# A change to a kernel

A Trainium2 kernel in Tile. Each change is traced through the code before it is run; then its result is given, and at the end why.

## The inputs

From the reference program:

~~~python
D_MODEL = 2048
BATCH = 1
SEQ = 512
DEPTH = 1
CHUNK = 64
LEFT_CHUNKS = 8
BAND = LEFT_CHUNKS + 1
MIX_WIDTH = D_MODEL
ATTN_WIDTH = MIX_WIDTH // 2
POOL_WIDTH = MIX_WIDTH - ATTN_WIDTH
HEAD_DIM = 128
N_HEADS = ATTN_WIDTH // HEAD_DIM
REL_CLIP = 128
POOL_WINDOWS = (2, 4, 8, 16)
N_POOL_GROUPS = len(POOL_WINDOWS)
POOL_GROUP = POOL_WIDTH // N_POOL_GROUPS
IN_WIDTH = 3 * ATTN_WIDTH + POOL_WIDTH
D_FF = 5632
CONV_WIDTH = 3
NORM_EPS = 1e-6
kernel_name = "hybrid_chunked_attn_multiscale_pool_convffn"
_drawn_inputs = setup_inputs
def setup_inputs(seed: int = 0) -> dict:
    key = jax.random.key(seed)
    ks = jax.random.split(key, 16)
    f32 = jnp.float32
    nrm = lambda k, shape, s: jax.random.normal(k, shape, f32) * s
    gain = lambda k, n: 1.0 + 0.02 * jax.random.normal(k, (DEPTH, n), f32)
    return {
        "x": nrm(ks[0], (BATCH, SEQ, D_MODEL), 1.0),
        "pre_mix_g": gain(ks[1], D_MODEL),
        "w_in": nrm(ks[2], (DEPTH, D_MODEL, IN_WIDTH), D_MODEL ** -0.5),
        "rel_bias": nrm(ks[3], (DEPTH, N_HEADS, 2 * REL_CLIP + 1), 0.1),
        "pool_w": nrm(ks[4], (DEPTH, N_POOL_GROUPS, POOL_GROUP, POOL_GROUP), POOL_GROUP ** -0.5),
        "pool_scale": gain(ks[5], POOL_WIDTH),
        "w_o": nrm(ks[6], (DEPTH, MIX_WIDTH, D_MODEL), MIX_WIDTH ** -0.5),
        "post_mix_g": gain(ks[7], D_MODEL),
        "pre_ffn_g": gain(ks[8], D_MODEL),
        "w_up": nrm(ks[9], (DEPTH, D_MODEL, 2 * D_FF), D_MODEL ** -0.5),
        "conv_w": nrm(ks[10], (DEPTH, CONV_WIDTH, 2 * D_FF), CONV_WIDTH ** -0.5),
        "conv_b": nrm(ks[11], (DEPTH, 2 * D_FF), 0.01),
        "w_down": nrm(ks[12], (DEPTH, D_FF, D_MODEL), D_FF ** -0.5),
        "post_ffn_g": gain(ks[13], D_MODEL),
    }
def setup_inputs(seed=0):
    import zlib
    import numpy as np
    out = dict(_drawn_inputs(seed))
    spreads = {}
    factors = {'pre_mix_g': 3.249,
     'rel_bias': 5.425,
     'pool_scale': 3.342,
     'post_mix_g': 3.428,
     'pre_ffn_g': 3.434,
     'conv_b': 6.831,
     'post_ffn_g': 4.813}
    for name, (base, spread) in spreads.items():
        noise = np.random.default_rng([zlib.crc32(name.encode()), seed]).standard_normal(out[name].shape)
        drawn = base * np.exp(spread * noise) if base else spread * noise
        out[name] = __import__('jax').numpy.asarray(drawn.astype(out[name].dtype))
    for name, factor in factors.items():
        out[name] = (out[name] * factor).astype(out[name].dtype)
    return out
~~~

## The kernel

This version passes the check below. Parts that the changes do not touch are left out, as marked.

~~~python
import math
from contextlib import ExitStack
import concourse.bass as bass
import concourse.tile as tile
from concourse import mybir
from concourse._compat import with_exitstack
from concourse.masks import make_identity
F32 = mybir.dt.float32
F32R = mybir.dt.float32r
AF = mybir.ActivationFunctionType
ALU = mybir.AluOpType
AX = mybir.AxisListType
P = 128
S = 512
D = 2048
NT = S // P
KD = D // P
CHUNK = 64
HEADS = 8
DH = 128
ATTN = HEADS * DH
WINDOWS = (2, 4, 8, 16)
F = 5632
KF = F // P
EPS = 1e-6
WARM = 9
NU = KF // 2
EARLY = 5
PAIRED = EARLY - 1
CU = 4
AHEAD = 3
T = S // 2
SCALE = 1.0 / math.sqrt(DH)
PAD = 16
V_PREMIX = 0
V_POSTMIX = V_PREMIX + KD
V_PREFFN = V_POSTMIX + KD
V_PSCALE = V_PREFFN + KD
V_CONV = V_PSCALE + 8
V_ALL = V_CONV + 4 * 2 * KF
def f32(ap):
    return ap.bitcast(F32)
def rows(w, r0, c0, a, b):
    return w[r0:r0 + a * P, c0:c0 + b].rearrange("(a p) c -> p a c", p=P)
class Weights:
    def __init__(self, specs, load, ahead):
        self.specs, self.load, self.ahead, self.tiles, self.used = specs, load, ahead, [], 0
    def prefetch(self, n=None):
        upto = min(len(self.specs), self.used + (self.ahead if n is None else n))
        while len(self.tiles) < upto:
            self.tiles.append(self.load(*self.specs[len(self.tiles)]))
    def get(self, name, ahead=None):
        assert self.specs[self.used][0] == name, (self.specs[self.used][0], name)
        self.used += 1
        self.prefetch(0)
        self.prefetch(ahead)
        tile_, self.tiles[self.used - 1] = self.tiles[self.used - 1], None
        return tile_
@with_exitstack
def encoder_layer(ctx: ExitStack, tc: tile.TileContext, x, xT, vecs, rel, post_mix, post_ffn,
# ... lines 61 to 63 left out
    const = ctx.enter_context(tc.tile_pool(name="const", bufs=1))
    phase = ctx.enter_context(ExitStack())
    big = phase.enter_context(tc.tile_pool(name="big", bufs=1))
    mixing = ctx.enter_context(ExitStack())
    acc = mixing.enter_context(tc.tile_pool(name="acc", bufs=1))
    psum = ctx.enter_context(tc.tile_pool(name="psum", bufs=1, space=bass.MemoryType.PSUM))
    singles = ctx.enter_context(ExitStack())
    def upper(name, stack):
        return stack.enter_context(tc.tile_pool(name=name, bufs=1, space=bass.MemoryType.PSUM, reuse_waits="tile"))
    upper_pool = upper("psb", singles)
    dram = ctx.enter_context(tc.tile_pool(name="dram", bufs=1, space=bass.MemoryType.DRAM))
    cycle = list(range(8))
    def bank(name, at=None):
        if at is None:
            at = cycle.pop(0)
            cycle.append(at)
        pool = psum if at < 2 else upper_pool
        return pool.tile([P, 512], F32, tag=f"ps{at}", bufs=1, name=name)
    def acc8(name, which, dt=F32):
        return acc.tile([P, 2048], dt, tag="acc" + which, bufs=2, name=name)
    def raw4(name):
        return big.tile([P, 1024], F32, tag="raw", bufs=6, name=name)
    def w4(name):
        return big.tile([P, 1024], F32R, tag="w4", bufs=8, name=name)
    vec = const.tile([P, V_ALL], F32, name="vec")
    nc.sync.dma_start(vec[:, :V_CONV], vecs[:, :V_CONV])
    ident = const.tile([P, P], F32, name="ident")
    make_identity(nc, ident)
    ones = const.tile([P, 1], F32, name="ones")
    nc.vector.memset(ones, 1.0)
    early = const.tile([P, P], F32, name="early")
    nc.vector.memset(early, 0.0)
    table = const.tile([P, 1], F32, name="table")
    nc.scalar.activation(table, ones, AF.Copy)
    mhalf = const.tile([P, NT], F32, name="mhalf")
    nc.vector.memset(mhalf, -0.5)
    idle = bank("idle")
    for _ in range(WARM):
        nc.tensor.matmul(idle[:, :P], early, early, start=True, stop=True)
    def col(v, i):
        return vec[:, v + i:v + i + 1]
    def split(hi, lo, src, scale=None):
        if scale is None:
            rounded = nc.scalar.activation(hi, src, AF.Copy)
            nc.vector.tensor_sub(lo, src, f32(hi))
        else:
            rounded = nc.scalar.activation(hi, src, AF.Copy, scale=scale)
            nc.vector.scalar_tensor_tensor(lo, src, scale, f32(hi), op0=ALU.mult, op1=ALU.subtract)
        split.last = rounded.ins
        return rounded.ins
    def load_w(name, src, a, b, ring=w4):
        n = a * b
        raw, hi, lo = raw4(name + "r"), ring(name + "h"), ring(name + "l")
        load_w.last = nc.sync.dma_start(raw[:, :n].rearrange("p (a b) -> p a b", a=a), src).ins
        split(hi[:, :n], lo[:, :n], raw[:, :n])
        return tuple(v[:, :n].rearrange("p (a b) -> p a b", a=a) for v in (hi, lo))
    def mm3(ps, l, r, first, last):
        nc.tensor.matmul(ps, l[0], r[0], start=first, stop=False)
        nc.tensor.matmul(ps, l[0], r[1], start=False, stop=False)
        nc.tensor.matmul(ps, l[1], r[0], start=False, stop=last)
    def whole(name):
        return big.tile([P, 8 * S], F32R, tag="hT", bufs=4, name=name)
    def hT4(name, shape):
        return whole(name).rearrange("p (s a b) -> p s a b", s=2, a=shape)
    def factor8(v, a):
        return v.rearrange("p (a s b) -> p s a b", s=2, a=a)
    def blk(hT, kb, sl=slice(None)):
        return tuple(hT[kb // 4][:, part, kb % 4, sl] for part in range(2))
    def part(w, *idx):
        return tuple(v[(slice(None),) + idx] for v in w)
    def token_sums(ps, squares):
        for t in range(NT):
            nc.tensor.matmul(ps[:, t:t + 1], squares[:, t * P:(t + 1) * P], ones, start=True, stop=True)
    def rstd(r, ssq):
        nc.vector.tensor_scalar(r, ssq, 1.0 / D, EPS, op0=ALU.mult, op1=ALU.add)
        wo_sums.mark = nc.gpsimd.tensor_tensor(r, r, mhalf[:, :r.shape[-1]], op=ALU.pow).ins
    def spread(ps, r):
        for t in range(NT):
            nc.tensor.transpose(ps[:, t * P:(t + 1) * P], r[:, t:t + 1].to_broadcast([P, P]), ident)
    def halves(name, w, c0, a, b):
        n = KD // a
        return [(f"{name}_{i}", rows(w, i * a * P, c0, a, b), a, b) for i in range(n)]
    def head_cols(what, h):
        return {"q": 0, "k": ATTN, "u": 3 * ATTN}[what] + h * P
    def qk_specs(h):
        return halves(f"q{h}", w_in, head_cols("q", h), 8, P), halves(f"k{h}", w_in, head_cols("k", h), 8, P)
    def v_specs(i):
        return halves(f"v{i}", w_in, 2 * ATTN + i * 512, 2, 512)
    def pm_spec(g):
        return [(f"pm{g}", pool_w[g].rearrange("(a p) c -> p a c", p=P), 2, 256)]
# ... lines 154 to 164 left out
    def wo_quarter(m, kh):
        return w_o[kh * ATTN:(kh + 1) * ATTN, m * ATTN:(m + 1) * ATTN]
    wo_sum = {i: dram.tile([ATTN, ATTN], F32, name=f"wo_sum{i}") for i in (5, 7, 6, 3)}
    wo_factor = {1: wo_quarter(0, 0), 2: wo_quarter(0, 1), 4: wo_quarter(1, 1), **wo_sum}
    WO_ORDER = 1, 2, 6, 7, 4, 5, 3
# ... lines 170 to 173 left out
    def wo_sums():
        def piece(src, r):
            return src[r * 256:(r + 1) * 256, :]
        steps = [(5, wo_quarter(1, 1), 0), (7, wo_quarter(0, 0), 0), (5, wo_quarter(1, 0), 1), (7, wo_quarter(1, 0), 1),
                 (6, wo_sum[5], 0), (6, wo_quarter(0, 0), 1), (3, wo_sum[6], 0), (3, wo_quarter(0, 1), 1)]
        for n, src, add in steps:
            for r in range(4):
                if add:
                    with tc.issue_after(wo_sums.mark):
                        nc.gpsimd.dma_start(piece(wo_sum[n], r), piece(src, r), accum_op=ALU.add)
                else:
                    with tc.issue_after(load_w.last):
                        nc.sync.dma_start(piece(wo_sum[n], r), piece(src, r))
                yield
    summing = wo_sums()
    weights = Weights(specs, load_w, 4)
    R = const.tile([P, S], F32, name="R")
    rt = const.tile([P, NT], F32, name="rt")
    const.tile([P, 40], F32, name="place")
    xt = [acc8(f"xT{i}", "AABB"[i]).rearrange("p (a b) -> p a b", a=4) for i in range(4)]
    hT = [hT4(f"hT{i}", 4) for i in range(4)]
    first = {}
    for s in [s for pair in zip(*qk_specs(0)) for s in pair]:
        first[s[0]] = raw4(s[0] + "r"), w4(s[0] + "h"), w4(s[0] + "l")
    ps0 = {what: bank(what + "0") for what in "qk"}
    chunks = {0: 1, 1: 3, 4: 4, 8: 4, 12: 4}
# ... lines 200 to 219 left out
    def mix(kb):
        return mixT[kb // 4][:, kb % 4, :]
    with tc.tile_pool(name="p1", bufs=2, reuse_waits="tile") as p1:
        def t512(tag, dt=F32, bufs=2):
            return p1.tile([P, S], dt, tag=tag, bufs=bufs, name=tag)
# ... lines 225 to 234 left out
        recip = p1.tile([P, len(WINDOWS), PAD], F32, name="recip", bufs=1)
# ... lines 236 to 239 left out
        pth = p1.tile([P, 1408], F32R, tag="pth", bufs=1, name="pth")
        ptl = p1.tile([P, 1408], F32R, tag="ptl", bufs=1, name="ptl")
        PT_AT, PT_Q = (0, 512, 896, 1152), (0, P, 2 * P, 2 * P)
# ... lines 243 to 247 left out
        def keep(what, h, ps):
            f = t512("tmp")
            nc.vector.tensor_mul(f, ps, R)
            hi, lo = t512(what + "h", F32R), t512(what + "l", F32R)
            split(hi, lo, f)
            state[what, h] = hi, lo
        def project(name, between=None):
            ps = bank(name)
            next(summing, None)
            for i in range(2):
                if i and between:
                    between()
                w = weights.get(f"{name}_{i}")
                for j in range(8):
                    kb = 8 * i + j
                    mm3(ps, part(w, j), blk(hT, kb), kb == 0, kb == KD - 1)
            return ps
        def head(what, h):
            keep(what, h, project(f"{what}{h}"))
# ... lines 267 to 279 left out
        def v_keep(i, ps):
            vh, vl = (acc8(f"v{p}{i}", "B", F32R).rearrange("p (a b) -> p a b", a=NT) for p in "hl")
            for t in range(NT):
                split(vh[:, t, :], vl[:, t, :], ps[t], rt[:, t:t + 1])
            state["v"] = vh, vl
        def load_bias(h):
            state["bias", h] = t512("bias", bufs=1)
            nc.sync.dma_start(state["bias", h], rel[h])
        def scores(h):
# ... lines 289 to 295 left out
            for t in range(NT):
# ... lines 297 to 301 left out
                nm = p1.tile([P, 1], F32, tag="st", bufs=16, name="nm")
                nc.vector.tensor_reduce(nm, s[:, :n], axis=AX.X, op=ALU.max, negate=True)
                sm = p1.tile([P, 1], F32, tag="st", bufs=16, name="sm")
                nc.scalar.activation(s[:, :n], s[:, :n], AF.Exp, bias=nm, accum_out=sm)
                rs = p1.tile([P, 1], F32, tag="st", bufs=16, name="rs")
# ... lines 307 to 311 left out
        def turn(h):
            probs = [state.pop(("p", h, t)) for t in range(NT)]
            pts = [bank(f"pt{h}_{k}") for k in range(3)]
            pts = [pts[0], pts[1][:, P:], pts[2][:, 2 * P:], pts[1][:, :P]]
            for k in (0, 1, 3, 2):
                for t in range(k, NT):
                    nc.tensor.transpose(pts[k][:, (t - k) * P:(t - k + 1) * P],
                                        probs[t][:, k * P:(k + 1) * P], ident)
            for k in range(NT):
                n, at = S - k * P, PT_AT[k] + k * P - PT_Q[k]
                split(pth[:, at:at + n], ptl[:, at:at + n], pts[k])
        def values(h):
            ps = bank(f"a{h}")
            d = slice((h % 4) * DH, (h % 4 + 1) * DH)
            for k in range(NT):
                sl = slice(PT_AT[k], PT_AT[k] + S - PT_Q[k])
                mm3(ps[:, PT_Q[k]:], part(state["v"], k, d), (pth[:, sl], ptl[:, sl]), k == 0, k == NT - 1)
            nc.scalar.activation(mix(h), ps, AF.Copy)
        def pool_proj(g, j):
            pool_keep(g, j, project(f"u{2 * g + j}"))
        def pool_keep(g, j, ps):
            w = WINDOWS[g]
            u = p1.tile([P, PAD + S], F32, tag="u", bufs=2, name="u")
# ... lines 335 to 337 left out
            while step < w:
                nxt = p1.tile([P, PAD + S], F32, tag="us", bufs=2, name="us")
# ... lines 340 to 343 left out
            edge = p1.tile([P, PAD], F32, tag="uf", bufs=2, name="uf")
# ... lines 345 to 353 left out
        def pool_mix(g, keep_):
            w = weights.get(f"pm{g}")
            d = [state.pop(("pool", g, a)) for a in range(2)]
            for j in range(2):
                ps = bank(f"pm{g}_{j}", 4 + j if g == 3 else None)
                for a in range(2):
                    mm3(ps, part(w, a, slice(j * P, (j + 1) * P)), d[a], a == 0, a == 1)
                keep_(HEADS + 2 * g + j, ps, col(V_PSCALE, 2 * g + j))
        def keep_mix(kb, ps, scale):
            nc.scalar.activation(mix(kb), ps, AF.Copy, scale=scale)
# ... lines 364 to 367 left out
        def spread1():
            spread(psr, rt)
            nc.vector.tensor_copy(R, psr)
        load_bias(0)
        q1 = project("q1", spread1)
# ... lines 373 to 397 left out
        def quarter(k, t, k0, n):
            kb = 8 * k + k0
            return mixT[kb // 4][:, kb % 4:kb % 4 + n, t * T:(t + 1) * T]
        first_h = [t512("s", F32R, bufs=4) for _ in range(4)]
        first_l = [z[:, a * S:(a + 1) * S] for z in (pth, ptl) for a in range(2)]
        def first_factor(kb, tb):
            at = kb % 2 * T + tb * P
            return tuple(v[kb // 2][:, at:at + P] for v in (first_h, first_l))
# ... lines 406 to 408 left out
        def difference(k0, n):
            b11, b12 = quarter(0, 0, k0, n), quarter(0, 1, k0, n)
            nc.vector.tensor_sub(b11, b11, b12)
        GROUPS = (0, 4), (4, 2), (6, 2)
# ... lines 413 to 421 left out
        for _ in summing:
            pass
        def eight(name, v=None):
            v = factor8(whole(name) if v is None else v, 8)
            return [v[:, :, :4, :], v[:, :, 4:, :]]
        wo_f = {i: eight(f"mf{i}") for i in (2, 6, 5, 3)}
        def put(f, k0, n, v):
            hi, lo = (f[k0 // 4][:, half, k0 % 4:k0 % 4 + n, :] for half in range(2))
            split(hi, lo, v)
        def mf(i, k0, n, v):
            put(wo_f[i], k0, n, v)
        def at(f, kb, sl=slice(None)):
            return tuple(f[kb // 4][:, half, kb % 4, sl] for half in range(2))
        def second(k0, n):
            mf(2, k0, n, quarter(1, 0, k0, n))
        def others(k0, n):
            b11, b12, b21, b22 = (quarter(k, t, k0, n) for k, t in ((0, 0), (0, 1), (1, 0), (1, 1)))
            mf(3, k0, n, b22)
            nc.vector.tensor_sub(b12, b22, b12)
            nc.vector.scalar_tensor_tensor(b22, b11, -1.0, b22, op0=ALU.mult, op1=ALU.subtract)
            mf(6, k0, n, b22)
            mf(5, k0, n, b11)
            nc.vector.scalar_tensor_tensor(b21, b22, -1.0, b21, op0=ALU.mult, op1=ALU.subtract)
# ... lines 445 to 458 left out
        def wo_product(i, cc, ps, between=None):
            for q in range(4):
                w = weights.get(f"wo{i}{cc}_{q}")
                if i == 3:
                    factors.prefetch(4 - len(weights.specs) + weights.used)
                for j in range(2):
                    kb = 2 * q + j
                    for t in range(2):
                        l = first_factor(kb, t) if i == 1 else at(wo_f[i], kb, slice(t * P, (t + 1) * P))
                        mm3(ps[t], l, part(w, j), kb == 0, kb == 7)
                if between:
                    between(q)
        def new_banks(name, at):
            return {(cc, t): bank(f"{name}{cc}{t}", at + 2 * cc + t) for cc in range(2) for t in range(2)}
        X = new_banks("mx", 0)
# ... lines 474 to 481 left out
    NC = (NU - 2) // CU
    H, C = S // 2, D // 2
    gd = [[dram.tile([P, CU, 2, H], F32, name=f"gd{c}_{i}") for i in range(2)] for c in range(NC)]
    gd_last = [dram.tile([P, 2, S], F32, name=f"gd{u}") for u in (NU - 2, NU - 1)]
    sums = {n: dram.tile([2 * P, C], F32, name=f"sum{n}") for n in ("11", "16", "53", "74", "57")}
    ctx.enter_context(tc.tile_pool(name="edge", bufs=1, side="right")).tile([P, 56], F32, name="edge")
    pr = ctx.enter_context(tc.tile_pool(name="pr", bufs=2, side="right", reuse_waits="tile"))
    ps_ = phase.enter_context(tc.tile_pool(name="side", bufs=1, side="right", reuse_waits="tile"))
    later, turns = {}, {}
    def side(name):
        return ps_.tile([P, S], F32, tag="side", bufs=1, name=name)
    def right_tile(tag, name, dt=F32R):
        n = turns[tag] = turns.get(tag, -1) + 1
        if later and n % (2 + LATER[tag]) >= 2:
            return later[tag](name, dt)
        return pr.tile([P, CU, S], dt, tag=tag, bufs=2, name=name)
    LATER = {"raw1": 1, "wh": 2, "wl": 1}
    def raw1(name, dt=F32):
        return right_tile("raw1", name, dt)
    def in_turn(dest, src):
        with tc.issue_after(in_turn.last):
            in_turn.last = nc.sync.dma_start(dest, src).ins
        return in_turn.last
    in_turn.last = load_w.last
    def w_block(j, l, c=0, cs=slice(0, C)):
        r = 256 * CU * c
        return w_down[r:r + 256 * CU, l * C + cs.start:l * C + cs.stop].rearrange(
            "(u j p) n -> p u j n", j=2, p=P)[:, :, j, :]
    wd_sum = {i: dram.tile([P, CU, C], F32, name=f"wd_sum{i}") for i in (5, 7, 6, 4)}
    def wd_sums():
        for n, src, add in ((5, w_block(0, 0), 0), (7, w_block(0, 1), 0), (5, w_block(0, 1), 1), (7, w_block(1, 1), 1),
                            (6, wd_sum[5], 0), (6, w_block(1, 1), 1), (4, wd_sum[6], 0), (4, w_block(1, 0), 1)):
            for u in range(CU):
                if add:
                    with tc.issue_after(factors.last_add):
                        nc.gpsimd.dma_start(wd_sum[n][:, u, :], src[:, u, :], accum_op=ALU.add)
                else:
                    with tc.issue_after(factors.last_load):
                        nc.sync.dma_start(wd_sum[n][:, u, :], src[:, u, :])
                yield
    def right(c, cc):
        cs = slice(cc * S, (cc + 1) * S)
        def load(j, l, ring=None):
            b = (ring or (later["raw2"] if j else raw1))(f"b{j}{l}")
            (nc.sync.dma_start if c else in_turn)(b, w_block(j, l, c, cs))
            return b
        def first_chunk(i):
            if i in (1, 2):
                return ahead.pop((cc, i), None) or load(i - 1, 0, later[f"raw{i}"] if cc else raw1)
            b = (raw1 if i in (7, 3) else later["raw2"])(f"b{i}")
            in_turn(b, w_block(1, 1, c, cs) if i == 3 else wd_sum[i][:, :, cs])
            return b
# ... lines 534 to 551 left out
            hi, lo = right_tile("wh", "bh"), right_tile("wl", "bl")
            split(hi, lo, v)
            order = yield hi, lo
    ORDER, LAST_ORDER = (1, 5, 7, 6, 2, 3, 4), (1, 2, 5, 7, 6, 3, 4)
    def order_of(c, cc):
        return LAST_ORDER if (c, cc) == (NC - 1, 1) else ORDER
    ORDER0 = ((0, 1), (0, 2), (1, 1), (1, 2), *((cc, i) for cc in range(2) for i in (5, 7, 6, 3, 4)))
    DEST = {1: "16", 5: "57", 7: "57", 6: "16", 2: "11", 3: "53", 4: "74"}
    ADDED = {2: 1, 3: 5, 4: 7}
    kept, begun, ahead = {}, set(), {}
    def multiply(l, r):
        ps = [bank(f"p{t}") for t in range(2)]
        for u in range(CU):
            for t in range(2):
                mm3(ps[t], part(l, u, slice(t * P, (t + 1) * P)), part(r, u), u == 0, u == CU - 1)
        return ps
# ... lines 568 to 586 left out
    x2d = [dram.tile([P, D], F32, name=f"x2d{t}") for t in range(2, NT)]
    def hold(tag, name, dt=F32R):
        return pr.tile([P, CU, S], dt, tag=tag, bufs=2, name=name)
    def hold_factor(tag, name):
        return [factor8(hold(tag, f"{name}{i}").rearrange("p a b -> p (a b)"), 4) for i in range(2)]
    def hold_rows(tag, name):
        return [hold(tag, f"{name}{i}", F32).rearrange("p a b -> p (a b)") for i in range(2)]
    class Factors:
        AHEAD, LOOK = 4, 6
        def __init__(self):
# ... lines 597 to 610 left out
            self.last = n - 1
            self.alone = *range(EARLY), n - 1
            self.raw, self.made, self.loaded, self.used = {}, [], 0, 0
            self.held = {"x": [], "r": []}
            self.homes = []
        def block(self, k, m, kh):
            return w_up[k // 2, k % 2, m, kh]
        def source(self, k, i):
            if i == 1:
                return "y"
            if i == 2:
                return "z"
            if i == 7:
                return "v" if k < EARLY else "y"
            if i in (6, 3) and k in (2, 3):
                return "v"
            return "w" if i == 4 and k in self.alone else "x"
        LOADS = {"x": (1, 1), "w": (1, 1), "y": (0, 0), "z": (0, 1), "v": (1, 0), "u": (0, 1)}
        def ahead(self, k, v):
            self.raw[k, "x"] = v
            nc.sync.dma_start(v, self.block(k, 1, 1))
            self.add(k, "x", 1, 0)
        def load(self, k, i):
# ... lines 634 to 637 left out
            held, n = (self.held["x"], 3) if in_x else (self.held["r"], 6)
            if len(held) >= n and held[-n] in self.raw:
                return False
            if in_x and p3 is None:
# ... lines 642 to 651 left out
        def add(self, k, what, m, kh):
            self.last_add = nc.gpsimd.dma_start(self.raw[k, what], self.block(k, m, kh), accum_op=ALU.add).ins
        def make(self, k, i):
            early, what = k < EARLY, self.source(k, i)
            v = self.raw[k, what]
            if i == 6 and k in (2, 3):
                nc.vector.tensor_add(v, v, self.raw.pop((k, "w")))
            if i == 3 and k:
                nc.vector.tensor_add(v, v, self.raw.pop((k, "u" if early else "z")))
            hi, lo = self.homes.pop(0) if self.homes else (w4("wfh"), w4("wfl"))
            split(hi, lo, v)
            if i == 4 and k not in self.alone:
                self.add(k, "x", 1, 0)
# ... lines 665 to 672 left out
            self.made.append(tuple(v.rearrange("p (a b) -> p a b", a=8) for v in (hi, lo)))
        def prefetch(self, n):
            upto = self.used + n + max(0, 2 - self.used)
            while n > 0 and len(self.made) < min(len(self.order), upto):
                self.look(upto + self.LOOK)
                self.make(*self.order[len(self.made)])
            if n > 0:
                self.look(upto + self.LOOK)
        def begin(self, homes):
            self.homes = homes
            while self.homes:
                self.look(len(self.made) + 1)
                self.make(*self.order[len(self.made)])
        def look(self, upto):
            while self.loaded < min(len(self.order), upto) and self.load(*self.order[self.loaded]):
                self.loaded += 1
        def get(self, n=AHEAD):
            self.used += 1
            self.prefetch(0)
            self.prefetch(n)
            v, self.made[self.used - 1] = self.made[self.used - 1], None
            return v
    def flat(v):
        return v.rearrange("p a b -> p (a b)")
    p3, factors = None, Factors()
    banks, gates, zs, t57, pairs = {}, {}, {}, {}, None
    def raw_x(name):
        return p3.tile([P, 1024], F32, tag="x", bufs=3, name=name)
    HOMES = {(0, "12"): 4, (1, "12"): 5, (2, "12"): 6, (3, "12"): 7, (4, "12"): 3,
             (0, "57"): 0, (1, "57"): 1, (2, "57"): 0, (3, "57"): 2,
             (0, "6"): 2, (1, "6"): 4, (2, "6"): 4,
             (0, "34"): 2, (1, "34"): 0, (2, "34"): 5, (3, "34"): 1}
    def half_bank(k, i):
        tag = {5: "57", 7: "57", 1: "12", 2: "12", 6: "6", 3: "34", 4: "34"}[i]
        if (k, i) == (3, 6):
            return banks[2, "6"][0], slice(T, S)
        if (k, tag) not in banks:
            banks[k, tag] = bank(f"q{tag}_{k}", HOMES[k, tag]),
        return banks[k, tag][0], slice(T, S) if i in (7, 2, 4) else slice(0, T)
    def pair_bank(k, i):
        tag = "57" if i in (5, 7) else "34"
        if (k, tag) not in banks:
            n = 2 if tag == "57" else k % 2
            banks[k, tag] = pairs.tile([P, 2, S], F32, tag=f"pair{n}", bufs=1, name=f"q{tag}_{k}")
        return banks[k, tag][:, int(i in (7, 4)), :]
    def begin_z(k):
        z = zs[k] = flat(new_z())
        q12 = banks.pop((k, "12"))[0]
        nc.scalar.activation(z[:, 3 * T:], q12[:, :T], AF.Copy)
        nc.vector.tensor_add(z[:, :T], q12[:, T:], z[:, 3 * T:])
    def begin_one(k):
        z, q1 = flat(new_z()), banks.pop((k, "1"))
        zs[k] = z
        nc.scalar.activation(z[:, 3 * T:], q1[:, :T], AF.Copy)
        nc.vector.tensor_add(z[:, 3 * T:], q1[:, T:], z[:, 3 * T:])
    def begin_two(k):
        z, q2 = zs[k], banks.pop((k, "2"))
        nc.vector.tensor_add(z[:, :T], q2[:, :T], z[:, 3 * T:])
        nc.vector.tensor_add(z[:, :T], q2[:, T:], z[:, :T])
    def keep_pair(k):
        q57 = banks.pop((k, "57"))
        t57[k] = v = side("t57").rearrange("p (a b) -> p a b", a=2)
        nc.scalar.activation(v, q57[:, :, :T], AF.Copy)
        nc.vector.tensor_add(v, q57[:, :, T:], v)
    def finish_six(k):
        z, q6, t = zs[k], banks.pop((k, "6")), t57.pop(k)
        v2 = z[:, 3 * T:]
        for half in range(2):
            nc.vector.tensor_add(v2, q6[:, half * T:(half + 1) * T], v2)
        nc.vector.tensor_add(z[:, T:3 * T].rearrange("p (a b) -> p a b", a=2), t,
                             v2[:, None, :].to_broadcast([P, 2, T]))
        nc.vector.tensor_add(v2, t[:, 0, :], z[:, 2 * T:3 * T])
    def done_bank(k, tag):
        return banks.pop((k, tag))[0]
    def begin_first():
        a, b = zs[0] = R, side("z0")
        q12 = done_bank(0, "12")
        nc.scalar.activation(b[:, T:], q12[:, :T], AF.Copy)
        nc.vector.tensor_add(a[:, :T], q12[:, T:], b[:, T:])
    def keep_first():
        a, b = zs[0]
        q6, q57 = done_bank(0, "6"), done_bank(0, "57")
        nc.vector.tensor_add(b[:, T:], q6[:, :T], b[:, T:])
        nc.vector.tensor_add(a[:, T:], q57[:, :T], b[:, T:])
        nc.vector.tensor_add(b[:, :T], q57[:, T:], b[:, T:])
        nc.vector.tensor_add(b[:, T:], q57[:, :T], b[:, :T])
    def keep_six(k):
        if k not in zs:
            begin_z(k)
        z = zs[k]
        if k == 3:
            q6 = done_bank(2, "6")[:, T:]
        elif k == 2:
            q6 = banks[2, "6"][0]
        else:
            q6 = done_bank(k, "6")
        q57, v2 = done_bank(k, "57"), z[:, 3 * T:]
        nc.vector.tensor_add(v2, q6[:, :T], v2)
        nc.vector.tensor_add(z[:, T:3 * T].rearrange("p (a b) -> p a b", a=2),
                             q57.rearrange("p (a b) -> p a b", a=2),
                             v2[:, None, :].to_broadcast([P, 2, T]))
        nc.vector.tensor_add(v2, q57[:, :T], z[:, 2 * T:3 * T])
    def both(f, kb):
        return f[kb // 4][:, :, kb % 4, :]
    def seven(k, i):
        w = factors.get()
        if k < PAIRED or k == PAIRED and i < 3:
            ps, half = half_bank(k, i)
            for kb in range(8):
                mm3(ps[:, half], part(w, kb), at(h_f[i], kb), kb == 0, kb == 7)
            return
        if i in (1, 2, 6):
            ps = banks[k, str(i)] = bank(f"q{i}_{k}", int(i == 2))
        else:
            ps = pair_bank(k, i)
        def wide(kb):
            nc.tensor.matmul(ps.rearrange("p (a b) -> p a b", a=2), w[0][:, kb], both(h_f[i], kb),
                             start=kb == 0, stop=kb == 7)
        for kb in range(7):
            wide(kb)
        for kb in range(8):
            nc.tensor.matmul(ps[:, :T], w[1][:, kb], at(h_f[i], kb)[0], start=False, stop=False)
        wide(7)
# ... lines 796 to 804 left out
    with tc.tile_pool(name="p2", bufs=1, reuse_waits="tile") as p2:
        ssq = p2.tile([P, NT, 4], F32, name="ssq")
        ssq2 = p2.tile([P, NT, 2], F32, name="ssq2")
        rms = [[p2.tile([P, 1], F32, name=f"r{n}{t}") for t in range(NT)] for n in "mx"]
        def square(t, n, v):
            nc.scalar.activation(side("junk"), v, AF.Square, accum_out=ssq[:, t, n:n + 1])
        def first_half(cc):
            return slice(cc * S, (cc + 1) * S)
        def second_half(cc):
            return slice((2 + cc) * S, (3 + cc) * S)
        def weigh(t, n, v, out):
            if n < 2:
                nc.vector.tensor_mul(out, v, gain[:, n * S:(n + 1) * S])
            else:
                nc.vector.scalar_tensor_tensor(out, v, -1.0, gain[:, n * S:(n + 1) * S], op0=ALU.mult, op1=ALU.mult)
        def mixed(n, cc, t, ps):
            own = slice((2 * cc + t) * S, (2 * cc + t + 1) * S)
            l0, l1 = first_half(cc), second_half(cc)
            if n == 1:
                nc.scalar.activation(pp[:, own], ps, AF.Copy)
            elif n == 2:
                if m[t] is None:
                    m[t] = acc8(f"m{t}", "A")
                v = m[t][:, l0]
                nc.vector.tensor_add(v, ps, pp[:, own])
                square(t, cc, v)
                weigh(t, cc, v, v)
            elif n == 6:
                if m[t + 2] is None:
                    m[t + 2] = acc8(f"m{t + 2}", "B")
                nc.vector.tensor_add(m[t + 2][:, l0], ps, pp[:, own])
            elif n == 7:
                nc.vector.tensor_add(m[t + 2][:, l1], ps, m[t + 2][:, l0])
            else:
                dest, i = {4: (m[t], 2 + cc), 5: (m[t + 2], 2 + cc), 3: (m[t + 2], cc)}[n]
                v = dest[:, i * S:(i + 1) * S]
                nc.vector.tensor_add(v, ps, m[t + 2][:, l1] if n == 4 else v)
                square(t if n == 4 else t + 2, i, v)
                weigh(t, i, v, v)
                if n == 5:
                    nc.vector.tensor_add(m[t + 2][:, l0], ps, m[t + 2][:, l0])
        def rstd2(r, parts):
            nc.vector.reduce_sum(r, parts, axis=AX.X)
            rstd(r, r)
        def load_x(t):
            xs = hold_rows("wl", f"x{t}")
            for j in range(2):
                nc.sync.dma_start(xs[j], x[(2 * t + j) * P:(2 * t + j + 1) * P, :])
            return xs
        def norm(t, j, xs, engines):
            v, r = m[2 * t + j], rms[0][2 * t + j]
            rstd2(r, ssq[:, 2 * t + j, :])
            for c in range(2):
                cs = slice(c * C, (c + 1) * C)
                nc.vector.scalar_tensor_tensor(v[:, cs], v[:, cs], r, xs[j][:, cs], op0=ALU.mult, op1=ALU.add)
                nc.scalar.activation(xs[j][:, cs], v[:, cs], AF.Square, accum_out=ssq2[:, 2 * t + j, c:c + 1])
            r = rms[1][2 * t + j]
            rstd2(r, ssq2[:, 2 * t + j, :])
            xn = hold("wh", f"xn{t}{j}", F32).rearrange("p a b -> p (a b)")
            for c in range(2):
                cs = slice(c * C, (c + 1) * C)
                if engines[c] == "A":
                    nc.scalar.activation(xn[:, cs], v[:, cs], AF.Copy, scale=r)
                else:
                    nc.vector.tensor_scalar_mul(xn[:, cs], v[:, cs], r)
            nc.sync.dma_start(x2d[j] if t else out[j * P:(j + 1) * P, :], v)
            return xn
        def turned(t, xn, first):
            h = [acc8(f"h{k}{t}", "AB"[t]).rearrange("p (a b) -> p a b", a=8) for k in range(2)]
            for q in range(8):
                ps = bank(f"xt{t}_{q}", first + q % (3 if t else 4))
                for i in range(2):
                    for j in range(2):
                        at_ = i * T + j * P
                        nc.tensor.transpose(ps[:, at_:at_ + P], xn[j][:, (2 * q + i) * P:(2 * q + i + 1) * P], ident)
                for i in range(2):
                    kb = 2 * q + i
                    nc.scalar.activation(h[kb // 8][:, kb % 8, :], ps[:, i * T:(i + 1) * T], AF.Copy,
                                         scale=col(V_PREFFN, kb))
                if t == 0 and q % 2:
                    k, k0 = divmod(2 * q - 2, 8)
                    put(gT[0][k], k0, 4, h[k][:, k0:k0 + 4, :])
                yield h
        for (cc, t), ps in X.items():
            mixed(1, cc, t, ps)
        for n, first_bank in ((2, 4), (6, 0), (7, 4), (4, 0)):
            B = new_banks(f"m{n}", first_bank)
# ... lines 892 to 895 left out
            if n == 7:
                xs = load_x(0)
                early_x = hold("raw1", "wx", F32).rearrange("p (j a) b -> p j (a b)", j=2)
                for k in range(2):
                    factors.ahead(k, early_x[:, k, :])
        xn = [norm(0, j, xs, "AA") for j in range(2)]
        xs = load_x(1)
        gT = [[eight(f"gT0{k}") for k in range(2)], None]
        turning = turned(0, xn, 4)
        for n in (5, 3):
            B = new_banks(f"m{n}", 4 if n == 5 else 0)
            for cc in range(2):
                late = (lambda q: h0.append(next(turning))) if n == 3 else None
                h0, ps = [], [B[cc, t] for t in range(2)]
                if (n, cc) == (3, 0):
                    late_h = whole("gT10")
                    homes = late_h.rearrange("p (i s n) -> p i s n", i=2, s=2)
                    factors.begin([(homes[:, i, 0, :], homes[:, i, 1, :]) for i in range(2)])
                if (n, cc) == (3, 1):
                    xn = []
                    def after(t):
                        mixed(3, 1, t, ps[t])
                        xn.append(norm(1, t, xs, "AA"))
                    wo_last(ps, late, after)
                    continue
                wo_product(n, cc, ps, late)
                for t in range(2):
                    mixed(n, cc, t, ps[t])
        gT[1] = [eight("gT10", late_h), eight("gT11")]
        h_f = {1: gT[0][0], 2: gT[0][1], 5: gT[1][0], 3: gT[1][1]}
        turning = turned(1, xn, 0)
        for k, i in factors.order[:2 * EARLY]:
            seven(k, i)
            if (k, i) == (1, 1):
                begin_first()
            for _ in range({(3, 1): 2, (3, 2): 3, (4, 1): 3}.get((k, i), 0)):
                h1 = next(turning)
        h0 = h0[-1]
        for i, tag in ((7, "wl"), (6, "wh"), (4, "raw1")):
            h_f[i] = hold_factor(tag, f"h{i}")
        def pieces(op):
            return [op(*(h[k][:, k0:k0 + 4, :] for k in range(2) for h in (h0, h1))) for k0 in (0, 4)]
        def combine(i, op):
            for k0, v in zip((0, 4), pieces(op)):
                put(h_f[i], k0, 4, v)
        def minus(a, b, out):
            nc.vector.tensor_sub(out, a, b)
            return out
        def minus_sum(a, b, out):
            nc.vector.scalar_tensor_tensor(out, a, -1.0, b, op0=ALU.mult, op1=ALU.subtract)
            return out
        rest = iter(factors.order[2 * EARLY:])
        combine(5, lambda b11, b12, b21, b22: minus(b11, b12, b11))
        combine(7, lambda b11, b12, b21, b22: minus(b22, b12, b12))
        seven(*next(rest))
        combine(6, lambda b11, b12, b21, b22: minus_sum(b11, b22, b11))
        pieces(lambda b11, b12, b21, b22: minus_sum(b11, b21, b21))
        seven(*next(rest))
        combine(3, lambda b11, b12, b21, b22: b22)
        seven(*next(rest))
        seven(*next(rest))
        keep_first()
        combine(4, lambda b11, b12, b21, b22: b21)
    mixing.close()
    p3 = phase.enter_context(tc.tile_pool(name="p3", bufs=2, reuse_waits="tile"))
    def taps(z, b, c):
        v = [col(V_CONV, 4 * b + i) for i in range(4)]
        nc.scalar.activation(c, z, AF.Identity, scale=v[2], bias=v[3])
        nc.vector.scalar_tensor_tensor(c[:, 1:], z[:, :S - 1], v[1], c[:, 1:], op0=ALU.mult, op1=ALU.add)
        nc.vector.scalar_tensor_tensor(c[:, 2:], z[:, :S - 2], v[0], c[:, 2:], op0=ALU.mult, op1=ALU.add)
    def new_z():
        return p3.tile([P, 2, S], F32, tag="z", name="z")
    def gate(u, z):
        a = p3.tile([P, 2, S], F32, tag="ca", name="ca")
        for j in range(2):
            taps(z[j], 2 * u + j, a[:, j, :])
        nc.scalar.activation(flat(a), flat(a), AF.Gelu_apprx_tanh)
        return a
    def product(u, g, z):
        for j in range(2):
            c = p3.tile([P, S], F32, tag="cb", name="cb")
            taps(z[j], KF + 2 * u + j, c)
            nc.vector.tensor_mul(g[:, j, :], g[:, j, :], c)
        if u < NC * CU:
            for i in range(2):
                nc.gpsimd.dma_start(gd[u // CU][i][:, u % CU, :, :], g[:, :, i * H:(i + 1) * H])
        else:
            nc.gpsimd.dma_start(gd_last[u - NC * CU], g)
    def rows_of(z):
        return z if isinstance(z, tuple) else (z[:, :S], z[:, S:])
    def keep_all(k):
        z = zs.pop(k)
        if k == 0:
            q34 = done_bank(k, "34")
            for v, half in ((z[0][:, T:], slice(0, T)), (z[1][:, :T], slice(T, S))):
                nc.vector.tensor_add(v, q34[:, half], v)
        elif k < PAIRED:
            nc.vector.tensor_add(z[:, T:3 * T], done_bank(k, "34"), z[:, T:3 * T])
        else:
            q34, v = banks.pop((k, "34")), z[:, T:3 * T].rearrange("p (a b) -> p a b", a=2)
            for half in range(2):
                nc.vector.tensor_add(v, q34[:, :, half * T:(half + 1) * T], v)
        u = k // 2
        if k % 2:
            product(u, gates.pop(u), rows_of(z))
        else:
            gates[u] = gate(u, rows_of(z))
    def first_left():
        def load(i, j):
            v = raw4(f"a{i}{j}").rearrange("p (u n) -> p u n", u=CU)
            in_turn(v, gd[0][i][:, :, j, :])
            return v
        def parts(v):
            hi, lo = (w4(f"a{p}").rearrange("p (u n) -> p u n", u=CU) for p in "hl")
            split(hi, lo, v)
            return hi, lo
        for j in range(2):
            yield parts(load(0, j))
    for _ in range(2):
        new_z()
    for _ in range(2):
        p3.tile([P, 2, S], F32, tag="ca", name="ca")
    for _ in range(3):
        raw_x("x")
    rights, lefts, firsts = [right(0, cc) for cc in range(2)], first_left(), []
    for r in rights:
        next(r)
    end = factors.last
    def next_first():
        _, i = ORDER0[len(firsts)]
        r = rights[0].send(i)
        firsts.append((i, next(lefts), r))
    up_banks, done = ctx.enter_context(ExitStack()), {}
    summing = wd_sums()
    for k, i in rest:
        if k == PAIRED and pairs is None:
            begin_z(k)
            singles.close()
            pairs = up_banks.enter_context(
                tc.tile_pool(name="pairs", bufs=1, space=bass.MemoryType.PSUM, reuse_waits="tile"))
            for n in (1, 2, 0):
                pairs.tile([P, 2, S], F32, tag=f"pair{n}", bufs=1, name="place")
        seven(k, i)
        if k > PAIRED and i == 1:
            begin_one(k)
        if k > PAIRED and i == 2:
            begin_two(k)
        done.setdefault(k, set()).add(i)
        if i == 1 and k > EARLY:
            next(summing, None)
        if k >= PAIRED and i in (5, 7) and {5, 7} <= done[k]:
            keep_pair(k)
        if (k, i) == (end, 7):
# ... lines 1049 to 1057 left out
        if i == 6:
            if k == 3:
                keep_six(2)
            if k < PAIRED:
                keep_six(k)
            elif k < end:
                finish_six(k)
            if k == 1:
                begin_z(2)
        if i == (4 if k < 2 else 3):
            keep_all(k)
            if k == 1:
                begin_z(3)
    up_banks.close()
    upper_pool = upper("psb", ctx)
    for n in range(2, 8):
        bank("place", n)
    cycle[:] = 4, 5, 0, 6, 7, 1, 2, 3
    firsts = [(i, multiply(l, r)) for i, l, r in firsts]
    phase.close()
    with tc.tile_pool(name="p4", bufs=2, reuse_waits="tile") as p4:
        def ring(tag, shape, n):
            return lambda name, dt=F32: p4.tile([P, *shape], dt, tag=tag, bufs=n, name=name)
# ... lines 1081 to 1089 left out
        def left(c):
            def load(i):
                g = half_g(f"gc{i}")
                (nc.sync.dma_start if c else in_turn)(g, gd[c][i])
                return [g[:, :, j, :] for j in range(2)]
# ... lines 1095 to 1097 left out
            while True:
# ... lines 1099 to 1112 left out
                hi, lo = slot_h("ah", F32R), slot_l("al", F32R)
                split(hi, lo, v[i])
                i = yield hi, lo
        def factors():
            nonlocal right_split
            for c in range(NC):
# ... lines 1119 to 1125 left out
                for cc, i in [(cc, i) for cc in range(2) for i in order_of(c, cc)] if c else ORDER0[2:]:
                    r = rs[cc].send(i)
                    right_split = split.last
                    if i not in made:
                        made[i] = ls.send(i)
                    yield c, cc, i, made[i], r
        ready, right_split = [], None
        def next_product():
            c, cc, i, l, r = ready.pop(0)
            keep_product(c, cc, i, multiply(l, r))
# ... lines 1136 to 1144 left out
        def last_g(i):
            v, hi, lo = scratch("gr"), slot_h("gh", F32R), slot_l("gl", F32R)
            v, hi, lo = (t.rearrange("p a b -> p (a b)").rearrange("p (j n) -> p j n", j=2) for t in (v, hi, lo))
            nc.sync.dma_start(v, gd_last[i])
            split(hi, lo, v)
            return hi, lo
        def last_w(i, cb, both):
            v = (slot_h, slot_l)[i]("wr").rearrange("p a b -> p (a b)").rearrange("p (j n) -> p j n", j=2)
            nc.sync.dma_start(v, rows(w_down, 256 * (NU - 2 + i), 512 * cb, 2, 512))
            hi, lo = both[:, :2, :], both[:, 2:, :]
            split(hi, lo, v)
            return hi, lo
# ... lines 1157 to 1163 left out
        def row(ring_, name):
            return ring_(name).rearrange("p a b -> p (a b)")
# ... lines 1166 to 1168 left out
        def load_sum(n, t, dest=None):
            if dest is None:
                dest = row((slot_h, slot_l)[t], f"sum{n}{t}")
            nc.sync.dma_start(dest, sums[n][t * P:(t + 1) * P, :])
            return dest
        y = [ring_(f"y{t}").rearrange("p a b -> p (a b)") if t < 2 else
             ring_(f"y{t}").rearrange("p a b c -> p (a b c)") for t, ring_ in enumerate((raw2, raw2, half_g, half_g))]
        def last_block(ps, i, t, cols):
            cb = cols.start // 512
            cs = slice(cols.start - cb * 512, cols.stop - cb * 512)
            for j in range(2):
                mm3(ps, part(gs[i], j, slice(t * P, (t + 1) * P)), part(ws[i, cb], j, cs),
                    i == j == 0, i == j == 1)
        def blocks(t):
            sizes = [512] * 3 + ([256] * 2 if t == NT - 1 else [512])
            ends = [sum(sizes[:i + 1]) for i in range(len(sizes))]
            return [slice(e - n, e) for e, n in zip(ends, sizes)]
        def piece(tag, bufs, n=S):
            return p4.tile([P, n], F32, tag=tag, bufs=bufs, name=tag)
# ... lines 1188 to 1227 left out
        def minus_both(v, a, b):
            nc.vector.scalar_tensor_tensor(v, a, -1.0, b, op0=ALU.mult, op1=ALU.subtract)
# ... lines 1230 to 1257 left out
def kernel(x, pre_mix_g, w_in, rel_bias, pool_w, pool_scale, w_o, post_mix_g,
# ... lines 1259 to 1266 left out
    def cols(v):
        return v.reshape(-1, P).T
# ... lines 1269 to 1275 left out
    ins = {
        "x": x[0], "xT": x[0].T, "vecs": vecs, "rel": rel, "post_mix": post_mix_g[0], "post_ffn": post_ffn_g[0],
        "w_in": w_in[0], "pool_w": pool_w[0], "w_o": w_o[0], "w_up": up_blocks, "w_down": w_down[0],
    }
    nc = bacc.Bacc("TRN2", target_bir_lowering=False, num_devices=1)
    arrays, aps = {}, []
    for name, a in ins.items():
        a = np.ascontiguousarray(a)
        arrays[f"in_{name}"] = a
        aps.append(nc.dram_tensor(f"in_{name}", a.shape, mybir.dt.from_np(a.dtype), kind="ExternalInput").ap())
    out = nc.dram_tensor("out_0", (S, D), F32, kind="ExternalOutput").ap()
# ... lines 1287 to 1291 left out
~~~

## The check

Each version is built for the chip and then run in the instruction-level simulator with its race detector on. The run must end, and the outputs must be finite and agree with the reference within bounds. A version can fail by a data race, a semaphore race, a deadlock, NaN or inf, wrong values, a read of memory that it has not written, or a refusal by the build. The simulator fills memory that was never written with NaN and refuses most reads of bytes that still belong to an earlier tile. Tile gives a tile its slot at its first write; tiles of one tag take their slots in the order in which the code first writes them, while other ready work may be reordered; a deadlock over slots is found when the kernel is built.

## Change 1, to the kernel above

~~~diff
--- before.py
+++ after.py
@@ -105,7 +105,7 @@
     def split(hi, lo, src, scale=None):
         if scale is None:
             rounded = nc.scalar.activation(hi, src, AF.Copy)
-            nc.vector.tensor_sub(lo, src, f32(hi))
+            split.low = nc.vector.tensor_sub(lo, src, f32(hi)).ins
         else:
             rounded = nc.scalar.activation(hi, src, AF.Copy, scale=scale)
             nc.vector.scalar_tensor_tensor(lo, src, scale, f32(hi), op0=ALU.mult, op1=ALU.subtract)
@@ -698,10 +698,10 @@
     banks, gates, zs, t57, pairs = {}, {}, {}, {}, None
     def raw_x(name):
         return p3.tile([P, 1024], F32, tag="x", bufs=3, name=name)
-    HOMES = {(0, "12"): 4, (1, "12"): 5, (2, "12"): 6, (3, "12"): 7, (4, "12"): 3,
-             (0, "57"): 0, (1, "57"): 1, (2, "57"): 0, (3, "57"): 2,
+    HOMES = {(0, "12"): 4, (1, "12"): 5, (2, "12"): 6, (3, "12"): 7, (4, "12"): 1,
+             (0, "57"): 0, (1, "57"): 3, (2, "57"): 0, (3, "57"): 2,
              (0, "6"): 2, (1, "6"): 4, (2, "6"): 4,
-             (0, "34"): 2, (1, "34"): 0, (2, "34"): 5, (3, "34"): 1}
+             (0, "34"): 2, (1, "34"): 0, (2, "34"): 5, (3, "34"): 3}
     def half_bank(k, i):
         tag = {5: "57", 7: "57", 1: "12", 2: "12", 6: "6", 3: "34", 4: "34"}[i]
         if (k, i) == (3, 6):
@@ -723,7 +723,7 @@
     def begin_one(k):
         z, q1 = flat(new_z()), banks.pop((k, "1"))
         zs[k] = z
-        nc.scalar.activation(z[:, 3 * T:], q1[:, :T], AF.Copy)
+        begin_one.copied = nc.scalar.activation(z[:, 3 * T:], q1[:, :T], AF.Copy).ins
         nc.vector.tensor_add(z[:, 3 * T:], q1[:, T:], z[:, 3 * T:])
     def begin_two(k):
         z, q2 = zs[k], banks.pop((k, "2"))
@@ -755,7 +755,7 @@
         nc.vector.tensor_add(b[:, T:], q6[:, :T], b[:, T:])
         nc.vector.tensor_add(a[:, T:], q57[:, :T], b[:, T:])
         nc.vector.tensor_add(b[:, :T], q57[:, T:], b[:, T:])
-        nc.vector.tensor_add(b[:, T:], q57[:, :T], b[:, :T])
+        return nc.vector.tensor_add(b[:, T:], q57[:, :T], b[:, :T]).ins
     def keep_six(k):
         if k not in zs:
             begin_z(k)
@@ -775,7 +775,10 @@
     def both(f, kb):
         return f[kb // 4][:, :, kb % 4, :]
     def seven(k, i):
-        w = factors.get()
+        if (k, i) == (EARLY, 2):
+            with tc.issue_after(begin_one.copied):
+                factors.prefetch(Factors.AHEAD - 1)
+        w = factors.get(Factors.AHEAD - ((k, i) == (EARLY, 1)))
         if k < PAIRED or k == PAIRED and i < 3:
             ps, half = half_bank(k, i)
             for kb in range(8):
@@ -949,13 +952,14 @@
         combine(7, lambda b11, b12, b21, b22: minus(b22, b12, b12))
         seven(*next(rest))
         combine(6, lambda b11, b12, b21, b22: minus_sum(b11, b22, b11))
-        pieces(lambda b11, b12, b21, b22: minus_sum(b11, b21, b21))
+        with tc.issue_after(split.low):
+            pieces(lambda b11, b12, b21, b22: minus_sum(b11, b21, b21))
         seven(*next(rest))
         combine(3, lambda b11, b12, b21, b22: b22)
         seven(*next(rest))
         seven(*next(rest))
-        keep_first()
-        combine(4, lambda b11, b12, b21, b22: b21)
+        with tc.issue_after(keep_first()):
+            combine(4, lambda b11, b12, b21, b22: b21)
     mixing.close()
     p3 = phase.enter_context(tc.tile_pool(name="p3", bufs=2, reuse_waits="tile"))
     def taps(z, b, c):
@@ -995,7 +999,12 @@
             q34, v = banks.pop((k, "34")), z[:, T:3 * T].rearrange("p (a b) -> p a b", a=2)
             for half in range(2):
                 nc.vector.tensor_add(v, q34[:, :, half * T:(half + 1) * T], v)
+        if k == 2:
+            zs["kept"] = z
+            return
         u = k // 2
+        if k == 3:
+            gates[u] = gate(u, rows_of(zs.pop("kept")))
         if k % 2:
             product(u, gates.pop(u), rows_of(z))
         else:
@@ -1029,13 +1038,14 @@
     summing = wd_sums()
     for k, i in rest:
         if k == PAIRED and pairs is None:
-            begin_z(k)
             singles.close()
             pairs = up_banks.enter_context(
                 tc.tile_pool(name="pairs", bufs=1, space=bass.MemoryType.PSUM, reuse_waits="tile"))
             for n in (1, 2, 0):
                 pairs.tile([P, 2, S], F32, tag=f"pair{n}", bufs=1, name="place")
         seven(k, i)
+        if (k, i) == (EARLY, 4):
+            begin_z(PAIRED)
         if k > PAIRED and i == 1:
             begin_one(k)
         if k > PAIRED and i == 2:
~~~

### Trace

1. The diff, hunk by hunk.
 - `split.low` records the VectorE subtract of an unscaled split. No buffer changes.
 - `HOMES`: (4,"12") moves from bank 3 to 1, (1,"57") from 1 to 3, (3,"34") from 1 to 3. Tags `ps1` (pool `psum`) and `ps3` (pool `upper_pool`), one buffer each.
 - `begin_one.copied` records the ScalarE copy out of q1.
 - `keep_first` returns its last VectorE add.
 - `seven`: an extra `factors.prefetch(3)` at (5,2), and `get(3)` at (5,1).
 - `issue_after` edges wrap the `minus_sum(b11, b21, b21)` pieces and `combine(4, ...)`.
 - `keep_all(2)` stores its z under `"kept"`; `gate` for it moves to `keep_all(3)`.
 - `begin_z(4)` moves from before `singles.close()` to after `seven(5, 4)`.

2. `split.low`. It is read at `with tc.issue_after(split.low)`, just after `combine(6, ...)`. That goes through `put`, which calls `split(hi, lo, v)` without scale, so the attribute exists and is the second piece's subtract. The pieces inside the block are VectorE instructions traced later, so the edge points backwards in program order. No cycle comes from it.

3. `begin_one.copied`. Is it set before (5,2)? `begin_one` runs for `k > PAIRED and i == 1`, so first after `seven(5, 1)`. The complete order list is in `__init__`, partly left out, but `begin_two` takes `zs[k]`, which `begin_one` creates, so (5,1) must precede (5,2). The attribute exists.

4. Prefetch counts. Take used = n after (5,1). `get(3)` fills up to n+3. If (5,2) is next, `prefetch(3)` again has upto n+3 and makes nothing new; `get(4)` then goes to n+1+4 = n+5. `prefetch(0)` makes nothing either, so the factor itself must already be made: index n is below n+3. The count is safe.

5. `keep_first` and `combine(4)`. The returned add reads q57 and writes `b[:, T:]`; all VectorE work of `combine(4)` is traced after it. The ScalarE roundings get no edge on another engine. This too is backwards.

6. The kept z. `zs["kept"] = z` at k=2, then `zs.pop("kept")` at k=3 with u = 1 gives `gate(1, ...)` before `product(1, gates.pop(1), ...)`. The tag `z` has two buffers, held by z2 and z3 until then. The next z is that of k=4, requested after (5,4) rather than at the first k=4 product. Nothing between needs a third z on the printed lines.

7. The moved `begin_z(4)`. It needs `zs[4]` before `finish_six(4)` at (4,6). Whether (5,4) precedes (4,6) depends on the order in `__init__`, left out. The printed `add(k, "x", 1, 0)` after factor 4 of a later k, and the `pair{k % 2}` tags, fit an interleaved order, but this cannot be closed from the printed lines. No verdict rests on it.
 Closing `singles` before reading q12_4 is lawful, because bank 1 is in `psum`: `pool = psum if at < 2 else upper_pool`. That part holds. The next paired user of bank 1 is (5,2), through `int(i == 2)`.

8. Bank 3. (1,"57") is taken by an entry of `rest` and read by `keep_six(1)`. (3,"34") is taken later and read by `keep_all(3)`. Do their lives overlap? `keep_six(1)` pops (1,"57") at (1,6), before the units of k=3 finish, as the former sharing of bank 1 by the same two keys also required. Bank 3 has lost q12_4, so nothing else in `HOMES` holds it.

9. Bank 1 in the early phase. Who else uses it between (4,1) and `begin_z(4)`? The early loop is `for k, i in factors.order[:2 * EARLY]`, with `turning = turned(1, xn, 0)` stepped inside it. In `turned`, `ps = bank(f"xt{t}_{q}", first + q % (3 if t else 4))`; with t=1 and first=0 the banks are q % 3:
 - after (3,1), two steps: q=0 bank 0, q=1 bank 1;
 - after (3,2), three steps: q=2 bank 2, q=3 bank 0, q=4 bank 1;
 - after (4,1), three steps: q=5 bank 2, q=6 bank 0, q=7 bank 1.
 The former map kept bank 3 for q12_4, outside {0, 1, 2}.

10. Following q=7. `seven(4, 1)` calls `half_bank(4, 1)`, which creates q12_4 with tag `ps1` and writes its half 0:T with matmuls. The three steps follow, and xt1_7 asks for tag `ps1` too, whose only buffer q12_4 holds. Tiles of one tag are first written in code order, so xt1_4 comes first, then q12_4, then xt1_7. The first transpose of xt1_7 must wait for q12_4's release.
 That release comes after every access of q12_4: the matmuls of (4,2), then the copy and add in `begin_z(4)`, the only place that pops (4,"12").

11. Could `begin_z(4)` be scheduled ahead of xt1_7, as other ready work? It writes z from `new_z()`, tag `z`, two buffers. z4 follows z2 and z3, so it needs one of their slots. z2 is last read by `gate` in `keep_all(3)` and z3 by `product` there. `keep_all(3)` follows (3,3), whose moving operand is `h_f[3]`, filled by `combine(3, ... b22)`.
 b22 is `h1[1]`. Its second piece, `k0 = 4`, covers blocks 4 to 7 of `h[1]`, that is kb 12 to 15. kb 14 and 15 come from q=7 through `nc.scalar.activation(h[kb // 8][:, kb % 8, :], ps[...])`. They come from xt1_7.

12. The cycle: xt1_7 waits for q12_4's release; that waits for `begin_z(4)`; that waits for a z slot; that waits for `keep_all(3)`; that waits for `h_f[3]`; that waits for xt1_7. The Trainium skill, under PSUM, gives 8 banks, and this code binds each to one tag with `bufs=1`, so no spare slot breaks it.
 Does it depend on the unseen order? If (4,1) came elsewhere in the ten early entries, three steps would still follow it at once, and any three consecutive q include one with q % 3 = 1. The cycle stands for every such order.

13. Would this be a silent overwrite instead? The tiles share a tag in one pool, so slot allocation tracks them and the transpose is not let through. A data race or a stale read does not arise; the builder runs out of instructions that can be scheduled.

14. Weighing. The extra order edges point backwards, the kept gate is consistent, and bank 3 is free for its new users. The position of (5,4) remains open because the order is left out; if wrong, it would be a Python error while tracing. The interleaving evidence makes that less likely. The certain fault on the printed lines is bank 1, claimed by q12_4 at (4,1) while xt1_7 still needs it. The forecast is a slot deadlock found when the kernel is built.

Verdict before the run: it deadlocks (chance of passing: 4 in 100).

### Result

The version deadlocked.

~~~text
DeadlockException: Deadlock detected!
Tile wv_5219 (needed by I-5220, InstDMACopy from kernel.py::503) is waiting for a slot of tag 'raw' of pool 'big' (bufs=6); all of that tag's slots are held by wu_4993, wv_4887, ww_5044, ww_5097, ww_5146, ww_5185.
Tile xt1_7_5090 (needed by I-5091, InstMatmult from kernel.py::882) is waiting for a slot of tag 'ps1' of pool 'psum' (bufs=1); all of that tag's slots are held by q12_4_5051.
Tile wfh_5099 (needed by I-5101, InstActivation from kernel.py::107) is waiting for a slot of tag 'w4' of pool 'big' (bufs=8); all of that tag's slots are held by wfh_4919, wfh_4947, wfh_4995, wfh_5046, wfl_4920, wfl_4948, wfl_4996, wfl_5047.
Tile h60_5130 (needed by I-5179, InstActivation from kernel.py::107) is waiting for a slot of tag 'wh' of pool 'pr' (bufs=2); all of that tag's slots are held by xn10_4731, xn11_4773.
If the tiles on a line above must be live at the same time, raise bufs= for their tag or give some of them another tag.
  line 1297, in kernel: with tile.TileContext(nc) as tc:
~~~

## Trying a fix

Steps 9 to 12 found it: `xt1_7_5090` waits for `ps1`, held by `q12_4_5051`; `xn10_4731` and `xn11_4773` stay held behind it. The swap of banks 1 and 3 in `HOMES` missed `turned`; q12_4 stays in bank 1, which `singles.close()` does not touch, so the transposes must take bank 3.

~~~diff
--- before.py
+++ after.py
@@ -876,5 +876,5 @@
             h = [acc8(f"h{k}{t}", "AB"[t]).rearrange("p (a b) -> p a b", a=8) for k in range(2)]
             for q in range(8):
-                ps = bank(f"xt{t}_{q}", first + q % (3 if t else 4))
+                ps = bank(f"xt{t}_{q}", (0, 3, 2)[q % 3] if t else first + q % 4)
                 for i in range(2):
                     for j in range(2):
~~~

The second turn then uses banks 0, 3 and 2, while the early 12 products hold 4, 5, 6, 7 and 1, so `xt1_7` needs no release of `q12_4`. Bank 3 is free once the last m3 product is read, before these transposes can start, and (1,"57") follows there. The remaining risk is `q2_5` in bank 1, which needs `begin_z(4)` first; that work needs only earlier products and a z slot, but the order is left out. A pass is likely. Chance of passing: 82 in 100.

The patched version passed the check.

The pass confirms that with bank 3 in place of bank 1 the second turn no longer closes the cycle; it was not run on a chip. The patch cures the fault for the check, adds no edge and keeps every line of the change. "the transposes must take bank 3" is too strong: banks 0 and 2 alone also avoid q12_4. Not tested alone: `factors.prefetch(Factors.AHEAD - 1)` in `seven`, which makes no factor after `get(3)`.

## Why change 1 failed

The rule that decides the case comes from the code and the description of the check: a tag with bufs=1 has one slot, and tiles of it are first written in code order; the slot is free only after its tile's last access (step 10), here a read. A deadlock follows when that reader depends on a later tile of the tag. Before the change q12_4 was on bank 3, which `first + q % 3` never gives.

On a chip. The build stops while the instructions are being ordered, so no program exists and nothing reaches a chip.

The trace in hindsight. The trace reached the real cause: steps 9 to 12, with q = 7 in step 10 deciding. Step 6 claims more than the printed lines give: "The next z is that of k=4" and "Nothing between needs a third z". `begin_one(5)` also calls `new_z()`, after (5, 1). If the left-out order puts (5, 1) before (5, 4), the next z is that of k=5. The cycle stands either way, since neither gets a slot before `gate` in `keep_all(3)` has read z2 or `product` there has read z3. Steps 11 and 12 go by (3, 3), but z2's slot does not need it: that `gate` needs the products of k=2, and (2, 3) among them reads the same `h_f[3]`.

Step 7's open doubt, whether `zs[4]` exists before (4, 6), rested on the left-out order. It is settled that tracing raised no Python error, since the build reached the ordering of instructions, and the patched version passed with that call after (5, 4).

Step 4 rightly finds that the extra prefetch makes nothing new, but stops at safety. The `issue_after` edge to `begin_one.copied` therefore falls on no factor's rounding, and `get(4)` makes the next factors outside the block.

To carry over. When an accumulator moves to another single-buffer PSUM bank, list every tile that takes that tag, also by a computed index such as `first + q % 3`, between its first write and its last reader, and check whether that reader depends on any of them.
